# A change to a kernel

A Trainium2 kernel in Tile. Each change is traced through the code before it is run; then its result is given, and at the end why.

## The inputs

From the reference program:

~~~python
D_MODEL = 1024
BATCH = 1
SEQ = 1024
DEPTH = 1
CHUNK = 64
MIX_W = D_MODEL
FOX_W = MIX_W // 2
LRU_W = MIX_W - FOX_W
FOX_HEADS = 8
FOX_HD = FOX_W // FOX_HEADS
LRU_BLOCKS = 8
LRU_BW = LRU_W // LRU_BLOCKS
LRU_C = 8.0
CONV_K = 4
D_FF = 4 * D_MODEL
Q_BLOCK = 128
LN_EPS = 1e-5
DN_ALPHA = (2.0 * DEPTH) ** 0.25
DN_BETA = (8.0 * DEPTH) ** -0.25
Q_OFF = 0
K_OFF = Q_OFF + FOX_W
V_OFF = K_OFF + FOX_W
LX_OFF = V_OFF + FOX_W
LG_OFF = LX_OFF + LRU_W
FG_OFF = LG_OFF + LRU_W
IN_COLS = FG_OFF + FOX_HEADS
kernel_name = "fox_rglru_macaron_deepnorm_block"
_drawn_inputs = setup_inputs
def setup_inputs(seed: int = 0) -> dict:
    key = jax.random.key(seed)
    ks = iter(jax.random.split(key, 32))
    f32 = jnp.float32
    def nrm(shape, scale):
        return jax.random.normal(next(ks), shape, f32) * scale
    d_in, d_ff = D_MODEL ** -0.5, D_FF ** -0.5
    x = jax.random.normal(next(ks), (BATCH, SEQ, D_MODEL), f32)
    w_in = nrm((DEPTH, D_MODEL, IN_COLS), d_in)
    w_in = w_in.at[:, :, V_OFF:V_OFF + FOX_W].multiply(DN_BETA)
    a0 = jax.random.uniform(next(ks), (DEPTH, LRU_W), f32, 0.9, 0.999)
    p = a0 ** (1.0 / LRU_C)
    lru_lambda = jnp.log(p) - jnp.log1p(-p)
    return {
        "x": x,
        "ffn1_w_gate": nrm((DEPTH, D_MODEL, D_FF), d_in),
        "ffn1_w_up": nrm((DEPTH, D_MODEL, D_FF), d_in),
        "ffn1_w_down": nrm((DEPTH, D_FF, D_MODEL), d_ff * DN_BETA),
        "ln1_g": 1.0 + nrm((DEPTH, D_MODEL), 0.02),
        "ln1_b": nrm((DEPTH, D_MODEL), 0.02),
        "w_in": w_in,
        "b_forget": 3.0 + nrm((DEPTH, FOX_HEADS), 0.1),
        "conv_w": nrm((DEPTH, CONV_K, LRU_W), CONV_K ** -0.5),
        "conv_b": nrm((DEPTH, LRU_W), 0.02),
        "rg_wa": nrm((DEPTH, LRU_BLOCKS, LRU_BW, LRU_BW), LRU_BW ** -0.5),
        "rg_ba": nrm((DEPTH, LRU_BLOCKS, LRU_BW), 0.02),
        "rg_wx": nrm((DEPTH, LRU_BLOCKS, LRU_BW, LRU_BW), LRU_BW ** -0.5),
        "rg_bx": nrm((DEPTH, LRU_BLOCKS, LRU_BW), 0.02),
        "lru_lambda": lru_lambda,
        "w_out": nrm((DEPTH, MIX_W, D_MODEL), (MIX_W ** -0.5) * DN_BETA),
        "ln2_g": 1.0 + nrm((DEPTH, D_MODEL), 0.02),
        "ln2_b": nrm((DEPTH, D_MODEL), 0.02),
        "ffn2_w_gate": nrm((DEPTH, D_MODEL, D_FF), d_in),
        "ffn2_w_up": nrm((DEPTH, D_MODEL, D_FF), d_in),
        "ffn2_w_down": nrm((DEPTH, D_FF, D_MODEL), d_ff * DN_BETA),
        "ln3_g": 1.0 + nrm((DEPTH, D_MODEL), 0.02),
        "ln3_b": nrm((DEPTH, D_MODEL), 0.02),
    }
def setup_inputs(seed=0):
    import zlib
    import numpy as np
    out = dict(_drawn_inputs(seed))
    spreads = {}
    factors = {'ln1_g': 2.671,
     'b_forget': 64.0,
     'rg_ba': 30.05,
     'rg_bx': 28.697,
     'ln2_g': 2.831,
     'ln2_b': 2.847,
     'ln3_g': 7.538,
     'ln3_b': 7.769}
    for name, (base, spread) in spreads.items():
        noise = np.random.default_rng([zlib.crc32(name.encode()), seed]).standard_normal(out[name].shape)
        drawn = base * np.exp(spread * noise) if base else spread * noise
        out[name] = __import__('jax').numpy.asarray(drawn.astype(out[name].dtype))
    for name, factor in factors.items():
        out[name] = (out[name] * factor).astype(out[name].dtype)
    return out
~~~

## The kernel

This version passes the check below. Parts that the changes do not touch are left out, as marked.

~~~python
import math
from contextlib import ExitStack, contextmanager
import concourse.bass as bass
import concourse.tile as tile
from concourse import mybir
from concourse._compat import with_exitstack
from concourse.masks import make_identity
F32 = mybir.dt.float32
F32R = mybir.dt.float32r
I32 = mybir.dt.int32
AF = mybir.ActivationFunctionType
ALU = mybir.AluOpType
PSUM = bass.MemoryType.PSUM
DRAM = bass.MemoryType.DRAM
P = 128
D = 1024
T = 1024
FF = 4096
KT = D // P
NT = T // P
H = 512
FOX = 512
HEADS = 8
Q_OFF, K_OFF, V_OFF, LX_OFF, LG_OFF, FG_OFF = 0, 512, 1024, 1536, 2048, 2560
ALPHA = 2.0 ** 0.25
EPS = 1e-5
VW = 256 + 2 * HEADS
GELU_C = math.sqrt(2.0 / math.pi)
def f32(ap):
    return ap.bitcast(F32)
class Block:
    def __init__(self, ctx, tc):
        self.tc, self.nc, self.ctx = tc, tc.nc, ctx
        self.n = 0
        self.A = {}
        def pool(name, bufs=1, **kw):
            return ctx.enter_context(tc.tile_pool(name=name, bufs=bufs, **kw))
        self.const = pool("const")
        self.rawp = pool("rawp", 2)
        self.rowp = pool("rowp", NT)
        self.small = pool("small", 4)
        self.dram = pool("scr", 1, space=DRAM)
        nc = self.nc
        self.ident = self.const.tile([P, P], F32, name="ident")
        make_identity(nc, self.ident)
        self.eps = self.const.tile([P, 1], F32, name="eps")
        nc.vector.memset(self.eps, EPS)
    @contextmanager
    def pool(self, name, bufs=1, **kw):
        with self.tc.tile_pool(name=self.nm(name), bufs=bufs, reuse_waits="tile", **kw) as p:
            yield p
    @contextmanager
    def banks(self):
        with self.pool("bank", 8, space=PSUM) as ps:
            yield lambda: ps.tile([P, H], F32, tag="b", name=self.nm("b"))
    def row(self):
        return self.rowp.tile([P, D], F32, tag="row", name=self.nm("row"))
    def rows(self):
        r = {i: self.row() for j in range(4) for i in (j, j + 4)}
        return [r[i] for i in range(NT)]
    def open_acc(self, src):
        self.acc = self.rows()
        for i in range(NT):
            self.nc.gpsimd.dma_start(self.acc[i], src[i * P:(i + 1) * P, :])
            self.scale_acc(i)
    def scale_acc(self, i):
        self.nc.gpsimd.tensor_scalar(self.acc[i], self.acc[i], ALPHA, 1.0, op0=ALU.mult, op1=ALU.mult)
    @contextmanager
    def psum(self):
        with self.pool("psS", 2, space=PSUM) as self.psS, self.pool("psA", 4, space=PSUM) as self.psA:
            yield
    def nm(self, s):
        self.n += 1
        return f"{s}_{self.n}"
    def s_tile(self):
        return self.psS.tile([P, 2, H], F32, tag="s", name=self.nm("s"))
    def s_banks(self):
        s = self.s_tile()
        return iter([s[:, 0, :], s[:, 1, :]]).__next__
    def a_tile(self):
        return self.psA.tile([P, H], F32, tag="a", name=self.nm("a"))
    def raw(self, shape):
        return self.rawp.tile(shape, F32, tag="raw", name=self.nm("raw"))
    def split(self, src, shape, pool, tag):
        nc = self.nc
        hi = pool.tile(shape, F32R, tag=tag, name=self.nm("hi"))
        lo = pool.tile(shape, F32R, tag=tag, name=self.nm("lo"))
        nc.scalar.copy(hi, src)
        nc.vector.tensor_tensor(lo, src, f32(hi), ALU.subtract)
        return hi, lo
    def split_ws(self, src, k):
        hi, lo = (self.wsp.tile([P, 4 * VW], F32R, tag="ws", name=self.nm("w"))[:, 0:D].rearrange("p (k c) -> p k c", k=k) for _ in range(2))
        self.nc.scalar.copy(hi, src)
        self.nc.vector.tensor_tensor(lo, src, f32(hi), ALU.subtract)
        return hi, lo
    def mm3(self, out, lhs, rhs, first, last):
        mm = self.nc.tensor.matmul
        (ah, al), (bh, bl) = lhs, rhs
        mm(out, ah, bh, start=first, stop=False)
        mm(out, ah, bl, start=False, stop=False)
        mm(out, al, bh, start=False, stop=last)
    def open_xT(self, pool):
        self.xT = [
            tuple(pool.tile([P, KT, H], F32R, name=self.nm(f"xT{half}{part}")) for part in "hl")
            for half in range(2)
        ]
# ... lines 107 to 115 left out
        for pt, k0, k1 in groups:
# ... lines 117 to 122 left out
    def load_gb(self, g, b):
        gb = self.raw([P, 2, D])
        for j, v in enumerate((g, b)):
            self.nc.sync.dma_start(gb[:, j, :], bass.AP(tensor=v.tensor, offset=v.offset, ap=[[0, P], [1, D]]))
        self.nc.gpsimd.tensor_scalar(gb[:, 0, :], gb[:, 0, :], -1.0, 1.0, op0=ALU.mult, op1=ALU.mult)
        return gb
    def layer_norm(self, i, gb):
        nc, v = self.nc, self.nc.vector
        a = self.acc[i]
        st = self.small.tile([P, 2, 6], F32, tag="st", name=self.nm("st"))
        for j in range(2):
            v.bn_stats(st[:, j, :], a[:, j * H:(j + 1) * H])
        s = self.small.tile([P, 8], F32, tag="ln", name=self.nm("ln"))
# ... lines 136 to 146 left out
        else:
            v.scalar_tensor_tensor(a, a, y, gb[:, 1, :], op0=ALU.mult, op1=ALU.add)
    def project(self, out, w, half, wsl=slice(0, P)):
        for k in range(KT):
            self.mm3(out, (w[0][:, k, wsl], w[1][:, k, wsl]), tuple(x[:, k, :] for x in self.xT[half]), k == 0, k == KT - 1)
    def down_tile(self, i, f_tiles, scale, halves=(0, 1)):
        ts = slice(i * P, (i + 1) * P)
        for d in halves:
            ds = slice(d * H, (d + 1) * H)
            pa = self.a_tile()
            for n, (h, w) in enumerate(f_tiles):
                self.mm3(pa, tuple(v[:, ts] for v in h), tuple(v[:, ds] for v in w), n == 0, n == len(f_tiles) - 1)
            self.nc.vector.scalar_tensor_tensor(self.acc[i][:, ds], pa, scale, self.acc[i][:, ds], op0=ALU.mult, op1=ALU.add)
    def down(self, f_tiles, scale, gb=None, after=None):
        for i in range(NT):
            self.down_tile(i, f_tiles, scale)
            if gb is not None:
                self.layer_norm(i, gb)
                if 2 <= i < 6:
                    after(i - 2)
        if gb is not None:
            for i in range(4, NT):
                after(i)
    def open_blocks(self, pool, names):
        for n in names:
            t = tuple(pool.tile([P, KT if n == "1" else 4, H], F32R, name=self.nm("A" + n)) for _ in range(2))
            if n == "1":
                self.A["11"] = tuple(v[:, 0:4, :] for v in t)
                self.A["12"] = tuple(v[:, 4:KT, :] for v in t)
            else:
                self.A[n] = t
    def transposed(self, rows, bank):
        out = []
        for g in range(2):
            pt = bank()
            for k in range(4):
                c = (4 * g + k) * P
                self.nc.tensor.transpose(pt[:, k * P:(k + 1) * P], rows[:, c:c + P], self.ident)
            out.append(pt.rearrange("p (k t) -> p k t", t=P))
        return out
    def block_parts(self, name, j, src, eng=None):
        hi, lo = (t[:, :, j * P:(j + 1) * P] for t in self.A[name])
        self.nc.scalar.copy(hi, src)
        (eng or self.nc.vector).tensor_tensor(lo, src, f32(hi), ALU.subtract)
    def blocks_1(self, j, rows, bank):
        a11, a12 = self.transposed(rows, bank)
        self.block_parts("11", j, a11)
        self.block_parts("12", j, a12)
    def blocks_2(self, j, rows1, rows2, bank, tp):
        nc, v = self.nc, self.nc.vector
        a11, a12 = self.transposed(rows1, bank)
        a21, a22 = self.transposed(rows2, bank)
        t21, t22, s1, s2 = (tp.tile([P, 4, P], F32, tag="t", name=self.nm("t")) for _ in range(4))
        nc.scalar.copy(t21, a21)
        v.tensor_tensor(s1, a22, t21, ALU.add)
        self.block_parts("s1", j, s1)
        v.tensor_tensor(s2, s1, a11, ALU.subtract)
        self.block_parts("s2", j, s2, nc.gpsimd)
        v.tensor_tensor(t22, a12, s2, ALU.subtract)
        self.block_parts("s4", j, t22, nc.gpsimd)
        v.tensor_tensor(t21, a11, t21, ALU.subtract)
        self.block_parts("s3", j, t21, nc.gpsimd)
        self.block_parts("22", j, a22)
    def gate_up(self, wg, wu, h_d, bank, tp, wsp, blocks_2, aside=None):
        nc, v = self.nc, self.nc.vector
        A = self.A
        views = [w.rearrange("(k p) f -> p k f", p=P) for w in (wg, wu)]
        def weights(pair, n, w):
            r = self.raw([P, KT, 2 * P])
            nc.sync.dma_start(r, views[n][:, :, pair * 2 * P:(pair + 1) * 2 * P])
            b11, b12 = r[:, 0:4, 0:P], r[:, 0:4, P:]
            b21, b22 = r[:, 4:KT, 0:P], r[:, 4:KT, P:]
            def parts(src):
                return self.split(src, [P, 4, P], wsp, "ws")
            def less(x, y):
                t = tp.tile([P, 4, P], F32, tag="t", name=self.nm("t"))
                v.tensor_tensor(t, x, y, ALU.subtract)
                return t
            w["11"] = parts(b11)
            if pair == 0:
                w["21"] = parts(b21)
                yield
            t1 = less(b12, b11)
            w["t1"] = parts(t1)
            t2 = less(b22, t1)
            w["t2"] = parts(t2)
            w["22"] = parts(b22)
            w["t3"] = parts(less(b22, b12))
            if pair:
                w["21"] = parts(b21)
            w["t4"] = parts(less(b21, t2))
            yield
        def product(out, w, a):
            for k in range(4):
                self.mm3(out, tuple(t[:, k, :] for t in w), tuple(t[:, k, :] for t in a), k == 0, k == 3)
        def halves(n):
            t = [self.row() for _ in range((n + 1) // 2)]
            return [t[k // 2][:, k % 2 * H:(k % 2 + 1) * H] for k in range(n)]
        class Matrix:
            def __init__(m, w, c):
                m.w, m.c = w, c
                m.p1, m.p5 = halves(2)
            def copy(m, out, n, a):
                x = bank()
                product(x, m.w[n], A[a])
                nc.scalar.copy(out, x)
            def plus(m, out, n, a, y):
                x = bank()
                product(x, m.w[n], A[a])
                v.tensor_tensor(out, x, y, ALU.add)
            def first(m):
                m.copy(m.p1, "11", "11")
            def second(m):
                m.plus(m.c[0], "21", "12", m.p1)
            def others(m):
                (u,), (c11, c12, c21, c22) = halves(1), m.c
                m.copy(m.p5, "t1", "s1")
                m.plus(u, "t2", "s2", m.p1)
                v.tensor_tensor(c12, u, m.p5, ALU.add)
                m.plus(c12, "22", "s4", c12)
                m.plus(u, "t3", "s3", u)
                v.tensor_tensor(c22, u, m.p5, ALU.add)
                yield
                m.plus(c21, "t4", "22", u)
        def silu(g):
            for t in g:
                nc.scalar.activation(t, t, AF.Silu)
        NP = FF // P // 2
        for pair in range(NP):
            wgu = [{}, {}]
            steps = [weights(pair, n, w) for n, w in enumerate(wgu)]
            for x in steps:
                next(x)
            gate = Matrix(wgu[0], None)
            gate.c = g = halves(4)
            if pair:
                h = [self.row() for _ in range(2)]
                up = Matrix(wgu[1], None)
            else:
                up = Matrix(wgu[1], None)
                h = [self.row() for _ in range(2)]
            up.c = [h[n][:, m * H:(m + 1) * H] for m in range(2) for n in range(2)]
            if pair == 0:
                for k, step in enumerate((gate.first, gate.second, up.first, up.second)):
                    step()
                    blocks_2(k)
                for x in steps:
                    next(x)
                for m in (gate, up):
                    list(m.others())
                    if m is gate:
                        silu(g)
            else:
                for m in (gate, up):
                    m.first()
                    for _ in m.others():
                        m.second()
                    if m is gate:
                        silu(g)
            for x, y in zip(up.c, g):
# ... lines 307 to 312 left out
    def down_ffn(self, wd, h_d, ln, after):
# ... lines 314 to 316 left out
        NF = FF // P
        chunks = [[2 * c, 2 * c + 1] for c in range(NF // 2 - 2)] + [list(range(NF - 4, NF))]
        with self.pool("dn_raw", 2) as rp, self.pool("dn_w", 8) as wp, self.pool("dn_h", 10) as hp:
            for chunk in chunks:
                tiles = []
                for f0 in chunk[::2]:
                    pairs = []
                    for src, pool in ((h_v, hp), (wd_v, wp)):
                        own = pool is hp or chunk is chunks[-1]
                        r = rp.tile([P, 2, D], F32, tag="r", name=self.nm("r")) if own else self.raw([P, 2, D])
                        nc.sync.dma_start(r, src[:, f0:f0 + 2, :])
                        pairs.append([self.split(r[:, j, :], [P, D], pool, "p") for j in range(2)])
                    tiles += list(zip(*pairs))
# ... lines 330 to 333 left out
    def log1p_exp_neg_abs(self, pool, x, shape):
        nc = self.nc
        e, z, z2, s = (pool.tile(shape, F32, name=self.nm("lp")) for _ in range(4))
        nc.scalar.activation(e, x, AF.Abs)
        nc.scalar.activation(e, e, AF.Exp, scale=-1.0)
# ... lines 339 to 348 left out
    def mixer_consts(self, conv_w, conv_b, wa, ba, wx, bx, lam, b_forget, w_in):
        nc, c = self.nc, self.const
        self.cw = c.tile([P, 4, 4], F32, name="cw")
        for k in range(4):
            nc.gpsimd.dma_start(self.cw[:, :, k], conv_w[k].rearrange("(c p) -> p c", p=P))
        vecs = []
        for nme, v in (("cb", conv_b), ("hba", ba.rearrange("b j -> (b j)")), ("hbx", bx.rearrange("b j -> (b j)")), ("lam", lam)):
            t = c.tile([P, 4], F32, name=nme)
            nc.gpsimd.dma_start(t, v.rearrange("(c p) -> p c", p=P))
            vecs.append(t)
        self.cb, self.hba, self.hbx, lam_t = vecs
        for t in (self.hba, self.hbx):
            nc.vector.tensor_scalar(t, t, 0.5, None, op0=ALU.mult)
        self.sp2 = c.tile([P, 4], F32, name="sp2")
        self.spm4 = c.tile([P, 4], F32, name="spm4")
        l1p = self.log1p_exp_neg_abs(c, lam_t, [P, 4])
        nc.vector.tensor_scalar(lam_t, lam_t, -1.0, 0.0, op0=ALU.mult, op1=ALU.max)
        nc.vector.tensor_tensor(l1p, l1p, lam_t, ALU.add)
        nc.vector.tensor_scalar(self.sp2, l1p, 2.0, None, op0=ALU.mult)
        nc.vector.tensor_scalar(self.spm4, l1p, -4.0, None, op0=ALU.mult)
        self.gate_src = [w.rearrange("(c two) i j -> two c i j", two=2) for w in (wa, wx)]
        self.gate_raw = c.tile([P, 2, P], F32, name="gate_raw")
        nc.gpsimd.memset(self.gate_raw, 0.0)
        self.bf = c.tile([P, HEADS], F32, name="bf")
        nc.gpsimd.dma_start(self.bf, bass.AP(tensor=b_forget.tensor, offset=b_forget.offset, ap=[[0, P], [1, HEADS]]))
        wr = c.tile([P, KT, HEADS], F32, name="wfr")
        nc.gpsimd.dma_start(wr, w_in.rearrange("(k p) f -> p k f", p=P)[:, :, FG_OFF:FG_OFF + HEADS])
        self.fgz = c.tile([P, NT, HEADS], F32, name="fgz")
        self.wf = wr
        self.tri = c.tile([P, P], F32, name="tri")
        self.ones = c.tile([P, P], F32, name="ones")
        nc.gpsimd.memset(self.ones, 1.0)
        nc.gpsimd.affine_select(self.tri, self.ones, pattern=[[1, P]], compare_op=ALU.is_ge, fill=0.0, base=0, channel_multiplier=-1)
    def gate_w(self, c, tp):
        raw = self.gate_raw
        for n, src in enumerate(self.gate_src):
            for b in range(2):
                self.nc.gpsimd.dma_start(raw[b * 64:(b + 1) * 64, n, b * 64:(b + 1) * 64], src[b, c])
        return self.split(raw, [P, 2, P], tp, "gw")
    def lru(self, c, half, s, tp, mix, state):
        nc, v = self.nc, self.nc.vector
        def tmp(tag, shape=(P, H), dt=F32):
            return tp.tile(list(shape), dt, tag=tag, name=self.nm(tag))
        zx = tp.tile([P, H + 3], F32, tag="zx", name=self.nm("zx"))
        if half == 0:
            v.memset(zx[:, 0:3], 0.0)
        else:
            v.tensor_copy(zx[:, 0:3], state["z"])
        nc.scalar.copy(zx[:, 3:], s[:, 0, :])
        if half == 0:
            state["z"] = self.small.tile([P, 3], F32, tag="zc", name=self.nm("zc"))
            v.tensor_copy(state["z"], zx[:, H:H + 3])
        g = tmp("g")
        nc.scalar.activation(g, s[:, 1, :], AF.Square)
        nc.gpsimd.tensor_scalar(g, g, 0.044715, 1.0, op0=ALU.mult, op1=ALU.add)
        v.tensor_tensor(g, g, s[:, 1, :], ALU.mult)
        nc.scalar.activation(g, g, AF.Tanh, scale=GELU_C)
        v.scalar_tensor_tensor(g, g, 1.0, s[:, 1, :], op0=ALU.add, op1=ALU.mult)
        u = tmp("u")
        v.tensor_scalar(u, zx[:, 3:], self.cw[:, c, 3:4], self.cb[:, c:c + 1], op0=ALU.mult, op1=ALU.add)
        for k in (2, 1, 0):
            v.scalar_tensor_tensor(u, zx[:, k:k + H], self.cw[:, c, k:k + 1], u, op0=ALU.mult, op1=ALU.add)
        uh, ul = tmp("ua", dt=F32R), tmp("ue", dt=F32R)
        nc.scalar.copy(uh, u)
        v.tensor_tensor(ul, u, f32(uh), ALU.subtract)
        gates = []
        for n in range(2):
            pa = self.a_tile()
            self.mm3(pa, tuple(w[:, n, :] for w in state["w"]), (uh, ul), True, True)
            gates.append(pa)
        t, tg, a, e = tmp("t"), tmp("tg"), tmp("ua"), tmp("ue")
        nc.scalar.activation(t, gates[0], AF.Tanh, bias=self.hba[:, c:c + 1], scale=0.5)
        nc.scalar.activation(tg, gates[1], AF.Tanh, bias=self.hbx[:, c:c + 1], scale=0.5)
        nc.scalar.activation(a, t, AF.Exp, bias=self.spm4[:, c:c + 1], scale=self.spm4[:, c:c + 1])
        nc.scalar.activation(t, t, AF.Tanh, bias=self.sp2[:, c:c + 1], scale=self.sp2[:, c:c + 1])
        v.tensor_scalar(a, a, 0.5, 0.5, op0=ALU.mult, op1=ALU.add)
        v.scalar_tensor_tensor(e, t, 1.0, a, op0=ALU.add, op1=ALU.mult)
        v.scalar_tensor_tensor(e, e, 2.0, a, op0=ALU.subtract, op1=ALU.mult)
        v.scalar_tensor_tensor(a, t, 1.0, e, op0=ALU.subtract, op1=ALU.mult)
        v.scalar_tensor_tensor(tg, tg, 1.0, u, op0=ALU.add, op1=ALU.mult)
        v.tensor_tensor(tg, tg, e, ALU.mult)
        nc.scalar.activation(t, t, AF.Sqrt)
        v.tensor_tensor(tg, tg, t, ALU.mult)
        v.tensor_tensor_scan(e, a, tg, 0.0 if half == 0 else state["h"], ALU.mult, ALU.add)
        if half == 0:
            state["h"] = self.small.tile([P, 1], F32, tag="hc", name=self.nm("hc"))
            v.tensor_copy(state["h"], e[:, H - 1:H])
        v.scalar_tensor_tensor(g, g, -0.5, e, op0=ALU.mult, op1=ALU.mult)
        hs = slice(half * H, (half + 1) * H)
        nc.scalar.copy(mix[0][:, hs], g)
        v.tensor_tensor(mix[1][:, hs], g, f32(mix[0][:, hs]), ALU.subtract)
    def forget(self):
        nc, v, c, z = self.nc, self.nc.vector, self.const, self.fgz
        l1p = self.log1p_exp_neg_abs(c, z, [P, NT, HEADS])
        v.scalar_tensor_tensor(z, z, 0.0, l1p, op0=ALU.min, op1=ALU.subtract)
        pre = l1p
        v.memset(pre[:, 0, :], 0.0)
        for i in range(1, NT):
            v.tensor_tensor(pre[:, i, :], pre[:, i - 1, :], z[:, i - 1, :], ALU.add)
        pc = self.a_tile()
        nc.tensor.matmul(pc[:, 0:64], self.tri, z.rearrange("p i h -> p (i h)"), start=True, stop=False)
        nc.tensor.matmul(pc[:, 0:64], self.ones, pre.rearrange("p i h -> p (i h)"), start=False, stop=True)
        v.tensor_copy(z.rearrange("p i h -> p (i h)"), pc[:, 0:64])
        pt = self.a_tile()
        nc.tensor.transpose(pt[0:64, 0:P], z.rearrange("p i h -> p (i h)"), self.ident)
        ct = c.tile([64, P], F32, name="ct")
        v.tensor_copy(ct, pt[0:64, 0:P])
        self.cum_d = self.dram.tile([HEADS, T], F32, name="cum_d")
        for i in range(NT):
            nc.gpsimd.dma_start(self.cum_d[:, i * P:(i + 1) * P], ct[i * HEADS:(i + 1) * HEADS, :])
    def mixer_in(self, w_in):
        nc = self.nc
        wv = w_in.rearrange("(k p) f -> p k f", p=P)
        self.q_d, self.k_d = (self.dram.tile([HEADS, 2, 64, T], F32, name=f"{n}_d") for n in "qk")
        self.v_d = self.dram.tile([HEADS, T, P], F32, name="v_d")
        self.mix_lru = []
        def load(off):
            r = self.raw([P, KT, 2 * P])
            nc.sync.dma_start(r, wv[:, :, off:off + 2 * P])
            return r
        def parts(r, j):
            return self.split_ws(r[:, :, j * P:(j + 1) * P], KT)
        with self.tc.tile_pool(name="lru_t", bufs=1, reuse_waits="tile") as tp, \
                self.tc.tile_pool(name="lru_g", bufs=4, reuse_waits="tile") as gp, \
                self.tc.tile_pool(name="ev", bufs=3, reuse_waits="tile") as ev:
            def lru_half(j, half):
                s = self.s_tile()
                self.project(s[:, 0, :], lw[j][0], half)
                self.project(s[:, 1, :], lw[j][1], half)
                self.lru(2 * cc + j, half, s, tp, mixes[j], states[j])
            def qk_half(j, half):
                s = self.s_tile()
                hs = slice(half * H, (half + 1) * H)
                for n, (w, scale, dst) in enumerate(zip(qw[j], (-0.125, 1.0), (self.q_d, self.k_d))):
                    self.project(s[:, n, :], w, half)
                    hl = [ev.tile([P, H], F32R, tag="ev", name=self.nm("ev")) for _ in range(2)]
                    nc.scalar.activation(hl[0], s[:, n, :], AF.Copy, scale=scale)
                    nc.vector.scalar_tensor_tensor(hl[1], s[:, n, :], scale, f32(hl[0]), op0=ALU.mult, op1=ALU.subtract)
                    h0 = 2 * (2 * cc + j)
                    for l in range(2):
                        nc.sync.dma_start(dst[h0:h0 + 2, l, :, hs], f32(hl[l]))
            def v_tile(i):
                pa = self.a_tile()
                ts = slice((i % 4) * P, (i % 4 + 1) * P)
                xh, xl = (x[:, :, ts] for x in self.xT[i // 4])
                width = VW if cc == 0 else 256
                for k in range(KT):
                    wh, wl = (w[:, k % 4, :] for w in vw[k // 4])
                    nc.tensor.matmul(pa[:, 0:width], xh[:, k, :], wh[:, 0:width], start=k == 0, stop=False)
                    nc.tensor.matmul(pa[:, 0:256], xh[:, k, :], wl[:, 0:256], start=False, stop=False)
                    nc.tensor.matmul(pa[:, 0:width], xl[:, k, :], wh[:, 0:width], start=False, stop=k == KT - 1)
                if cc == 0:
                    z = self.fgz[:, i, :]
                    nc.vector.tensor_tensor(z, pa[:, 256:256 + HEADS], self.bf, ALU.add)
                    nc.vector.tensor_tensor(z, z, pa[:, 256 + HEADS:VW], ALU.add)
                hl = ev.tile([P, 4, 2, 64], F32R, tag="ev", name=self.nm("evv"))
                pv = pa[:, 0:256].rearrange("p (h d) -> p h d", h=4)
                for par in range(2):
                    hi, lo = hl[:, par::2, par, :], hl[:, par::2, 1 - par, :]
                    nc.scalar.copy(hi, pv[:, par::2, :])
                    nc.vector.tensor_tensor(lo, pv[:, par::2, :], f32(hi), ALU.subtract)
                nc.sync.dma_start(self.v_d[4 * cc:4 * cc + 4, i * P:(i + 1) * P].rearrange("h t d -> t h d"),
                                  f32(hl.rearrange("p h l d -> p h (l d)")))
            for cc in range(2):
                lraw = [load(LX_OFF + cc * 256), load(LG_OFF + cc * 256)]
                mixes = [tuple(self.hp.tile([P, T], F32R, tag="h", name=self.nm("mix")) for _ in range(2)) for _ in range(2)]
                states = [{"w": self.gate_w(2 * cc + j, gp)} for j in range(2)]
                lw = [[parts(r, j) for r in lraw] for j in range(2)]
                for half in range(2):
                    lru_half(0, half)
                    lru_half(1, half)
                qraw = [load(Q_OFF + cc * 256), load(K_OFF + cc * 256)]
                qw = []
                for j in range(2):
                    qw.append([parts(r, j) for r in qraw])
                    for half in range(2):
                        qk_half(j, half)
                r = load(V_OFF + cc * 256)
                vw = []
                for g in range(2):
                    ks = slice(4 * g, 4 * g + 4)
                    hi, lo = (self.wsp.tile([P, 4, VW], F32R, tag="ws", name=self.nm("wv")) for _ in range(2))
# ... lines 531 to 541 left out
                self.mix_lru += mixes
    def out_w(self, w_out, row0):
        w = []
        wv = w_out.rearrange("(f p) d -> p f d", p=P)
        for c in range(2):
            r = self.raw([P, 2, D])
            f0 = row0 // P + 2 * c
            self.nc.sync.dma_start(r, wv[:, f0:f0 + 2, :])
            for j in range(2):
                w.append(tuple(t[:, 0, :] for t in self.split_ws(r[:, j:j + 1, :], 1)))
        return w
    def attention(self, w_out, mixp):
# ... lines 554 to 557 left out
        with self.pool("att_p", 3) as pp, self.pool("att_t", 1) as tp, self.pool("att_pt", 6) as ptp, self.pool("att_qk", 2) as qkp:
            def load(h):
                q, kh, kl = (qkp.tile([P, T], F32R, tag=t, name=self.nm(t)) for t in ("q", "kh", "kl"))
                vt = qkp.tile([P, NT, P], F32R, tag="v", name=self.nm("v"))
                cum = qkp.tile([P, T], F32, tag="cum", name=self.nm("cum"))
                nc.sync.dma_start(f32(q), self.q_d[h].rearrange("l d t -> (l d) t"))
                for j in range(2):
                    rows = slice(64 * j, 64 * j + 64)
                    nc.sync.dma_start(f32(kh[rows]), self.k_d[h, 0])
                    nc.sync.dma_start(f32(kl[rows]), self.k_d[h, 1])
                nc.sync.dma_start(f32(vt), self.v_d[h].rearrange("(j p) d -> p j d", p=P))
                row = self.cum_d[h:h + 1, :]
                nc.sync.dma_start(cum, bass.AP(tensor=row.tensor, offset=row.offset, ap=[[0, P], [1, T]]))
                return q, kh, kl, vt, cum
            def probs(h, i):
# ... lines 573 to 582 left out
                p = pp.tile([P, T], F32, tag="p", name=self.nm("p"))
                nc.gpsimd.affine_select(cum[:, ts], cum[:, ts], pattern=[[-1, P]], compare_op=ALU.is_ge, fill=1e30, base=0, channel_multiplier=1)
                m = self.small.tile([P, 4], F32, tag="m", name=self.nm("m"))
# ... lines 586 to 590 left out
            def to_pT(h, i, p):
                if i % 2:
                    pts[h, i // 2] = [tuple(ptp.tile([P, 4, 256], F32R, tag="pt", name=self.nm("pt")) for _ in range(2))
# ... lines 594 to 604 left out
            def values(h, qt):
# ... lines 606 to 618 left out
                if b:
# ... lines 620 to 622 left out
                    if qt == 0 and h < HEADS - 1:
                        for l in range(2):
                            nc.sync.dma_start(mix_d[h // 2][l], f32(mixes[h // 2][l]))
            heads, pts, ps, outs, mixes = {}, {}, {}, {}, {}
            mix_d = [self.dram.tile([2, P, T], F32, name=f"mix{c}_d") for c in range(3)]
            units = [(h, i) for h in range(HEADS) for i in reversed(range(NT))]
            fill = [(i, d) for i in range(NT) for d in range(2)]
            AHEAD = 2
            heads[0] = load(0)
            for n in range(len(units) + AHEAD + 1):
                if n < len(units):
# ... lines 634 to 636 left out
                    if i == NT - 1:
                        if h % 2 == 0:
                            outs[h // 2] = tp.tile([P, T], F32, tag="o", name=self.nm("o"))
                        else:
                            mixes[h // 2] = tuple(mixp.tile([P, T], F32R, tag="h", name=self.nm("mix")) for _ in range(2))
# ... lines 642 to 651 left out
            for c in range(3):
                self.mix_fox.append(tuple(self.hp.tile([P, T], F32R, tag="h", name=self.nm("mix")) for _ in range(2)))
# ... lines 654 to 664 left out
):
    nc = tc.nc
    blk = Block(ctx, tc)
    xf = x[0]
    h_d = [blk.dram.tile([FF // P, P, T], F32, name=f"h{n}_d") for n in range(2)]
    x2_d = blk.dram.tile([T, D], F32, name="x2_d")
    REST = ("s1", "s2", "s4", "s3")
    with blk.pool("xr", side="right") as xr, blk.pool("gu_ws", 16, side="right") as wsp, \
# ... lines 673 to 675 left out
        rows = blk.rows()
# ... lines 677 to 683 left out
        blk.gate_up(ffn1_w_gate[0], ffn1_w_up[0], h_d[0], bank, tp, wsp, lambda j: blk.blocks_2(j, rows[j], rows[j + 4], bank, tp), lambda: blk.mixer_consts(
# ... lines 685 to 698 left out
        wsp = right.enter_context(blk.pool("gu_ws", 16, side="right"))
# ... lines 700 to 702 left out
        def normed(i):
            nc.gpsimd.dma_start(x2_d[i * P:(i + 1) * P, :], blk.acc[i])
            if i < 4:
                blk.blocks_1(i, blk.acc[i], blk.s_banks())
        blk.down(list(zip(blk.mix_fox, w_fox)), 1.0, gb, normed)
        left.close()
    with blk.pool("xl") as xl, blk.pool("gu_t", 4) as tp, blk.banks() as bank:
        blk.open_blocks(xl, REST)
        blk.gate_up(ffn2_w_gate[0], ffn2_w_up[0], h_d[1], bank, tp, wsp, lambda j: blk.blocks_2(j, blk.acc[j], blk.acc[j + 4], bank, tp))
# ... lines 712 to 716 left out
_INS = ['x', 'ffn1_w_gate', 'ffn1_w_up', 'ffn1_w_down', 'ln1_g', 'ln1_b', 'w_in', 'b_forget', 'conv_w', 'conv_b',
        'rg_wa', 'rg_ba', 'rg_wx', 'rg_bx', 'lru_lambda', 'w_out', 'ln2_g', 'ln2_b',
        'ffn2_w_gate', 'ffn2_w_up', 'ffn2_w_down', 'ln3_g', 'ln3_b']
_OUTS = [((1, T, D), 'float32')]
def kernel(**inputs):
# ... lines 722 to 728 left out
    for name in _INS:
        a = _np.ascontiguousarray(inputs[name])
        arrays[f"in_{name}_dram"] = a
        args.append(nc.dram_tensor(f"in_{name}_dram", a.shape, _mybir.dt.from_np(a.dtype), kind="ExternalInput").ap())
    for i, (shape, dtype) in enumerate(_OUTS):
        dt = _mybir.dt.from_np(_np.dtype(dtype))
        args.append(nc.dram_tensor(f"out_{i}_dram", shape, dt, kind="ExternalOutput").ap())
# ... lines 736 to 740 left out
~~~

## The check

Each version is built for the chip and then run in the instruction-level simulator with its race detector on. The run must end, and the outputs must be finite and agree with the reference within bounds. A version can fail by a data race, a semaphore race, a deadlock, NaN or inf, wrong values, a read of memory that it has not written, or a refusal by the build. The simulator fills memory that was never written with NaN and refuses most reads of bytes that still belong to an earlier tile. Tile gives a tile its slot at its first write; tiles of one tag take their slots in the order in which the code first writes them, while other ready work may be reordered; a deadlock over slots is found when the kernel is built.

## Change 1, to the kernel above

~~~diff
--- before.py
+++ after.py
@@ -175,49 +175,61 @@
                 self.A["12"] = tuple(v[:, 4:KT, :] for v in t)
             else:
                 self.A[n] = t
-    def transposed(self, rows, bank):
-        out = []
-        for g in range(2):
-            pt = bank()
-            for k in range(4):
-                c = (4 * g + k) * P
-                self.nc.tensor.transpose(pt[:, k * P:(k + 1) * P], rows[:, c:c + P], self.ident)
-            out.append(pt.rearrange("p (k t) -> p k t", t=P))
-        return out
+    def transposed(self, rows, half, bank):
+        pt = bank()
+        for k in range(4):
+            c = (4 * half + k) * P
+            self.nc.tensor.transpose(pt[:, k * P:(k + 1) * P], rows[:, c:c + P], self.ident)
+        return pt.rearrange("p (k t) -> p k t", t=P)
     def block_parts(self, name, j, src, eng=None):
         hi, lo = (t[:, :, j * P:(j + 1) * P] for t in self.A[name])
         self.nc.scalar.copy(hi, src)
         (eng or self.nc.vector).tensor_tensor(lo, src, f32(hi), ALU.subtract)
     def blocks_1(self, j, rows, bank):
-        a11, a12 = self.transposed(rows, bank)
-        self.block_parts("11", j, a11)
-        self.block_parts("12", j, a12)
-    def blocks_2(self, j, rows1, rows2, bank, tp):
+        for half, name in enumerate(("11", "12")):
+            self.block_parts(name, j, self.transposed(rows, half, bank))
+    def blocks_2(self, rows, bank, tmp):
         nc, v = self.nc, self.nc.vector
-        a11, a12 = self.transposed(rows1, bank)
-        a21, a22 = self.transposed(rows2, bank)
-        t21, t22, s1, s2 = (tp.tile([P, 4, P], F32, tag="t", name=self.nm("t")) for _ in range(4))
-        nc.scalar.copy(t21, a21)
-        v.tensor_tensor(s1, a22, t21, ALU.add)
-        self.block_parts("s1", j, s1)
-        v.tensor_tensor(s2, s1, a11, ALU.subtract)
-        self.block_parts("s2", j, s2, nc.gpsimd)
-        v.tensor_tensor(t22, a12, s2, ALU.subtract)
-        self.block_parts("s4", j, t22, nc.gpsimd)
-        v.tensor_tensor(t21, a11, t21, ALU.subtract)
-        self.block_parts("s3", j, t21, nc.gpsimd)
-        self.block_parts("22", j, a22)
-    def gate_up(self, wg, wu, h_d, bank, tp, wsp, blocks_2, aside=None):
+        r1, r2 = rows[0:4], rows[4:NT]
+        t21, s = [], []
+        for j in range(4):
+            t21.append(tmp())
+            s.append(tmp())
+            nc.scalar.copy(t21[j], self.transposed(r2[j], 0, bank))
+            v.tensor_tensor(s[j], self.transposed(r2[j], 1, bank), t21[j], ALU.add)
+            self.block_parts("s1", j, s[j])
+        yield
+        for j in range(4):
+            v.tensor_tensor(s[j], s[j], self.transposed(r1[j], 0, bank), ALU.subtract)
+            self.block_parts("s2", j, s[j], nc.gpsimd)
+        yield
+        for j in range(4):
+            v.tensor_tensor(s[j], self.transposed(r1[j], 1, bank), s[j], ALU.subtract)
+            self.block_parts("s4", j, s[j], nc.gpsimd)
+        yield
+        for j in range(4):
+            v.tensor_tensor(t21[j], self.transposed(r1[j], 0, bank), t21[j], ALU.subtract)
+            self.block_parts("s3", j, t21[j], nc.gpsimd)
+        yield
+        for j in range(4):
+            self.block_parts("22", j, self.transposed(r2[j], 1, bank))
+        yield
+    def gate_up(self, wg, wu, h_d, rows, bank, tp, wsp, aside=None):
         nc, v = self.nc, self.nc.vector
         A = self.A
         views = [w.rearrange("(k p) f -> p k f", p=P) for w in (wg, wu)]
+        def block(dt=F32):
+            return wsp.tile([P, 4, P], dt, tag="ws", name=self.nm("ws"))
         def weights(pair, n, w):
             r = self.raw([P, KT, 2 * P])
             nc.sync.dma_start(r, views[n][:, :, pair * 2 * P:(pair + 1) * 2 * P])
             b11, b12 = r[:, 0:4, 0:P], r[:, 0:4, P:]
             b21, b22 = r[:, 4:KT, 0:P], r[:, 4:KT, P:]
             def parts(src):
-                return self.split(src, [P, 4, P], wsp, "ws")
+                hi, lo = block(F32R), block(F32R)
+                nc.scalar.copy(hi, src)
+                v.tensor_tensor(lo, src, f32(hi), ALU.subtract)
+                return hi, lo
             def less(x, y):
                 t = tp.tile([P, 4, P], F32, tag="t", name=self.nm("t"))
                 v.tensor_tensor(t, x, y, ALU.subtract)
@@ -225,85 +237,92 @@
             w["11"] = parts(b11)
             if pair == 0:
                 w["21"] = parts(b21)
-                yield
+            yield
             t1 = less(b12, b11)
             w["t1"] = parts(t1)
+            yield
             t2 = less(b22, t1)
             w["t2"] = parts(t2)
+            yield
             w["22"] = parts(b22)
+            yield
             w["t3"] = parts(less(b22, b12))
+            yield
             if pair:
                 w["21"] = parts(b21)
             w["t4"] = parts(less(b21, t2))
             yield
-        def product(out, w, a):
-            for k in range(4):
-                self.mm3(out, tuple(t[:, k, :] for t in w), tuple(t[:, k, :] for t in a), k == 0, k == 3)
         def halves(n):
             t = [self.row() for _ in range((n + 1) // 2)]
             return [t[k // 2][:, k % 2 * H:(k % 2 + 1) * H] for k in range(n)]
         class Matrix:
-            def __init__(m, w, c):
-                m.w, m.c = w, c
+            def __init__(m):
+                m.w = {}
                 m.p1, m.p5 = halves(2)
-            def copy(m, out, n, a):
+            def product(m, n, a):
                 x = bank()
-                product(x, m.w[n], A[a])
-                nc.scalar.copy(out, x)
-            def plus(m, out, n, a, y):
-                x = bank()
-                product(x, m.w[n], A[a])
-                v.tensor_tensor(out, x, y, ALU.add)
-            def first(m):
-                m.copy(m.p1, "11", "11")
-            def second(m):
-                m.plus(m.c[0], "21", "12", m.p1)
-            def others(m):
-                (u,), (c11, c12, c21, c22) = halves(1), m.c
-                m.copy(m.p5, "t1", "s1")
-                m.plus(u, "t2", "s2", m.p1)
-                v.tensor_tensor(c12, u, m.p5, ALU.add)
-                m.plus(c12, "22", "s4", c12)
-                m.plus(u, "t3", "s3", u)
-                v.tensor_tensor(c22, u, m.p5, ALU.add)
-                yield
-                m.plus(c21, "t4", "22", u)
+                for k in range(4):
+                    self.mm3(x, tuple(t[:, k, :] for t in m.w[n]), tuple(t[:, k, :] for t in A[a]), k == 0, k == 3)
+                return x
+            def one(m):
+                nc.scalar.copy(m.p1, m.product("11", "11"))
+            def two(m):
+                v.tensor_tensor(m.c[0], m.product("21", "12"), m.p1, ALU.add)
+            def five(m):
+                (m.u,) = halves(1)
+                nc.scalar.copy(m.p5, m.product("t1", "s1"))
+            def six(m):
+                v.tensor_tensor(m.u, m.product("t2", "s2"), m.p1, ALU.add)
+                v.tensor_tensor(m.c[1], m.u, m.p5, ALU.add)
+            def three(m):
+                v.tensor_tensor(m.c[1], m.product("22", "s4"), m.c[1], ALU.add)
+            def seven(m):
+                v.tensor_tensor(m.u, m.product("t3", "s3"), m.u, ALU.add)
+                v.tensor_tensor(m.c[3], m.u, m.p5, ALU.add)
+            def four(m):
+                v.tensor_tensor(m.c[2], m.product("t4", "22"), m.u, ALU.add)
         def silu(g):
             for t in g:
                 nc.scalar.activation(t, t, AF.Silu)
-        NP = FF // P // 2
-        for pair in range(NP):
-            wgu = [{}, {}]
-            steps = [weights(pair, n, w) for n, w in enumerate(wgu)]
-            for x in steps:
-                next(x)
-            gate = Matrix(wgu[0], None)
-            gate.c = g = halves(4)
-            if pair:
+        for pair in range(FF // P // 2):
+            gate = Matrix()
+            gate.c = halves(4)
+            if pair == 0:
+                up = Matrix()
                 h = [self.row() for _ in range(2)]
-                up = Matrix(wgu[1], None)
             else:
-                up = Matrix(wgu[1], None)
                 h = [self.row() for _ in range(2)]
+                up = Matrix()
             up.c = [h[n][:, m * H:(m + 1) * H] for m in range(2) for n in range(2)]
+            w = [weights(pair, n, m.w) for n, m in enumerate((gate, up))]
             if pair == 0:
-                for k, step in enumerate((gate.first, gate.second, up.first, up.second)):
-                    step()
-                    blocks_2(k)
-                for x in steps:
+                blocks = self.blocks_2(rows, bank, block)
+                for x in w:
                     next(x)
+                gate.one()
+                next(blocks)
+                gate.two()
+                up.one()
+                for x in w:
+                    next(x)
+                up.two()
+                for step in ("five", "six", "three", "seven", "four"):
+                    if step != "four":
+                        next(blocks)
+                        for x in w:
+                            next(x)
+                    for m in (gate, up):
+                        getattr(m, step)()
+                silu(gate.c)
+            else:
+                for x in w:
+                    list(x)
                 for m in (gate, up):
-                    list(m.others())
+                    for step in ("one", "five", "six", "three", "seven", "two", "four"):
+                        getattr(m, step)()
                     if m is gate:
-                        silu(g)
-            else:
-                for m in (gate, up):
-                    m.first()
-                    for _ in m.others():
-                        m.second()
-                    if m is gate:
-                        silu(g)
-            for x, y in zip(up.c, g):
+                        silu(gate.c)
+            for x, y in zip(up.c, gate.c):
                 v.tensor_tensor(x, x, y, ALU.mult)
             for n in range(2):
                 store = nc.gpsimd.dma_start(h_d[2 * pair + n], h[n])
@@ -323,7 +342,7 @@
                     pairs = []
                     for src, pool in ((h_v, hp), (wd_v, wp)):
                         own = pool is hp or chunk is chunks[-1]
-                        r = rp.tile([P, 2, D], F32, tag="r", name=self.nm("r")) if own else self.raw([P, 2, D])
+                        r = rp.tile([P, 8 * VW], F32, tag="r", name=self.nm("r"))[:, 0:2 * D].rearrange("p (f d) -> p f d", f=2) if own else self.raw([P, 2, D])
                         nc.sync.dma_start(r, src[:, f0:f0 + 2, :])
                         pairs.append([self.split(r[:, j, :], [P, D], pool, "p") for j in range(2)])
                     tiles += list(zip(*pairs))
@@ -462,31 +481,29 @@
         self.q_d, self.k_d = (self.dram.tile([HEADS, 2, 64, T], F32, name=f"{n}_d") for n in "qk")
         self.v_d = self.dram.tile([HEADS, T, P], F32, name="v_d")
         self.mix_lru = []
-        def load(off):
-            r = self.raw([P, KT, 2 * P])
-            nc.sync.dma_start(r, wv[:, :, off:off + 2 * P])
-            return r
-        def parts(r, j):
-            return self.split_ws(r[:, :, j * P:(j + 1) * P], KT)
+        def columns(*offs):
+            r = self.raw([P, 2, KT, P])
+            for n, off in enumerate(offs):
+                nc.sync.dma_start(r[:, n], wv[:, :, off:off + P])
+            return [self.split_ws(r[:, n], KT) for n in range(2)]
         with self.tc.tile_pool(name="lru_t", bufs=1, reuse_waits="tile") as tp, \
                 self.tc.tile_pool(name="lru_g", bufs=4, reuse_waits="tile") as gp, \
                 self.tc.tile_pool(name="ev", bufs=3, reuse_waits="tile") as ev:
-            def lru_half(j, half):
+            def lru_half(c, half):
                 s = self.s_tile()
-                self.project(s[:, 0, :], lw[j][0], half)
-                self.project(s[:, 1, :], lw[j][1], half)
-                self.lru(2 * cc + j, half, s, tp, mixes[j], states[j])
-            def qk_half(j, half):
+                self.project(s[:, 0, :], lw[0], half)
+                self.project(s[:, 1, :], lw[1], half)
+                self.lru(c, half, s, tp, mix, state)
+            def qk_half(c, half):
                 s = self.s_tile()
                 hs = slice(half * H, (half + 1) * H)
-                for n, (w, scale, dst) in enumerate(zip(qw[j], (-0.125, 1.0), (self.q_d, self.k_d))):
+                for n, (w, scale, dst) in enumerate(zip(qw, (-0.125, 1.0), (self.q_d, self.k_d))):
                     self.project(s[:, n, :], w, half)
                     hl = [ev.tile([P, H], F32R, tag="ev", name=self.nm("ev")) for _ in range(2)]
                     nc.scalar.activation(hl[0], s[:, n, :], AF.Copy, scale=scale)
                     nc.vector.scalar_tensor_tensor(hl[1], s[:, n, :], scale, f32(hl[0]), op0=ALU.mult, op1=ALU.subtract)
-                    h0 = 2 * (2 * cc + j)
                     for l in range(2):
-                        nc.sync.dma_start(dst[h0:h0 + 2, l, :, hs], f32(hl[l]))
+                        nc.gpsimd.dma_start(dst[2 * c:2 * c + 2, l, :, hs], f32(hl[l]))
             def v_tile(i):
                 pa = self.a_tile()
                 ts = slice((i % 4) * P, (i % 4 + 1) * P)
@@ -507,23 +524,23 @@
                     hi, lo = hl[:, par::2, par, :], hl[:, par::2, 1 - par, :]
                     nc.scalar.copy(hi, pv[:, par::2, :])
                     nc.vector.tensor_tensor(lo, pv[:, par::2, :], f32(hi), ALU.subtract)
-                nc.sync.dma_start(self.v_d[4 * cc:4 * cc + 4, i * P:(i + 1) * P].rearrange("h t d -> t h d"),
+                nc.gpsimd.dma_start(self.v_d[4 * cc:4 * cc + 4, i * P:(i + 1) * P].rearrange("h t d -> t h d"),
                                   f32(hl.rearrange("p h l d -> p h (l d)")))
-            for cc in range(2):
-                lraw = [load(LX_OFF + cc * 256), load(LG_OFF + cc * 256)]
-                mixes = [tuple(self.hp.tile([P, T], F32R, tag="h", name=self.nm("mix")) for _ in range(2)) for _ in range(2)]
-                states = [{"w": self.gate_w(2 * cc + j, gp)} for j in range(2)]
-                lw = [[parts(r, j) for r in lraw] for j in range(2)]
+            for c in range(4):
+                mix = tuple(self.hp.tile([P, T], F32R, tag="h", name=self.nm("mix")) for _ in range(2))
+                self.mix_lru.append(mix)
+                state = {"w": self.gate_w(c, gp)}
+                lw = columns(LX_OFF + c * P, LG_OFF + c * P)
+                qw = None
                 for half in range(2):
-                    lru_half(0, half)
-                    lru_half(1, half)
-                qraw = [load(Q_OFF + cc * 256), load(K_OFF + cc * 256)]
-                qw = []
-                for j in range(2):
-                    qw.append([parts(r, j) for r in qraw])
-                    for half in range(2):
-                        qk_half(j, half)
-                r = load(V_OFF + cc * 256)
+                    lru_half(c, half)
+                    qw = qw or columns(Q_OFF + c * P, K_OFF + c * P)
+                    qk_half(c, half)
+                if c % 2 == 0:
+                    continue
+                cc = c // 2
+                r = self.raw([P, KT, 2 * P])
+                nc.sync.dma_start(r, wv[:, :, V_OFF + cc * 256:V_OFF + (cc + 1) * 256])
                 vw = []
                 for g in range(2):
                     ks = slice(4 * g, 4 * g + 4)
@@ -539,7 +556,6 @@
                     v_tile(i)
                 if cc == 0:
                     self.forget()
-                self.mix_lru += mixes
     def out_w(self, w_out, row0):
         w = []
         wv = w_out.rearrange("(f p) d -> p f d", p=P)
@@ -622,12 +638,12 @@
                     v.tensor_tensor(lo, t[:, cols], f32(hi), ALU.subtract)
                     if qt == 0 and h < HEADS - 1:
                         for l in range(2):
-                            nc.sync.dma_start(mix_d[h // 2][l], f32(mixes[h // 2][l]))
+                            nc.gpsimd.dma_start(mix_d[h // 2][l], f32(mixes[h // 2][l]))
             heads, pts, ps, outs, mixes = {}, {}, {}, {}, {}
             mix_d = [self.dram.tile([2, P, T], F32, name=f"mix{c}_d") for c in range(3)]
             units = [(h, i) for h in range(HEADS) for i in reversed(range(NT))]
             fill = [(i, d) for i in range(NT) for d in range(2)]
-            AHEAD = 2
+            AHEAD = 3
             heads[0] = load(0)
             for n in range(len(units) + AHEAD + 1):
                 if n < len(units):
@@ -681,7 +697,7 @@
                 nc.gpsimd.dma_start(rows[i], xf[i * P:(i + 1) * P, :])
         for j in range(4):
             blk.blocks_1(j, rows[j], bank)
-        blk.gate_up(ffn1_w_gate[0], ffn1_w_up[0], h_d[0], bank, tp, wsp, lambda j: blk.blocks_2(j, rows[j], rows[j + 4], bank, tp), lambda: blk.mixer_consts(
+        blk.gate_up(ffn1_w_gate[0], ffn1_w_up[0], h_d[0], rows, bank, tp, wsp, lambda: blk.mixer_consts(
             conv_w[0], conv_b[0], rg_wa[0], rg_ba[0], rg_wx[0], rg_bx[0], lru_lambda[0], b_forget[0], w_in[0]))
     with blk.psum():
         blk.open_acc(xf)
@@ -708,7 +724,7 @@
         left.close()
     with blk.pool("xl") as xl, blk.pool("gu_t", 4) as tp, blk.banks() as bank:
         blk.open_blocks(xl, REST)
-        blk.gate_up(ffn2_w_gate[0], ffn2_w_up[0], h_d[1], bank, tp, wsp, lambda j: blk.blocks_2(j, blk.acc[j], blk.acc[j + 4], bank, tp))
+        blk.gate_up(ffn2_w_gate[0], ffn2_w_up[0], h_d[1], blk.acc, bank, tp, wsp)
     right.close()
     with blk.psum():
         blk.open_acc(x2_d)
~~~

### Trace

1. Hunks, in order.
- `transposed` takes a `half` and uses one bank per call. `blocks_1` makes two calls.
- `blocks_2` becomes a generator with five yields. Its eight temporaries come from `tmp()`, which is `block` on `wsp` tag "ws" (16 slots), no longer from `tp` tag "t".
- `weights` gains yields. `Matrix` is split into `one` to `seven`, and pair 0 is interleaved with `blocks`. This touches tags "row" (8 slots), "b" (8 banks), "ws" and "t".
- `down_ffn` gives own `r` tiles 8*VW columns and views 2*D of them.
- `mixer_in` loops over `c` in 0..3, with `columns`, one `mix`, one `state`, and q/v stores on the gpsimd queue.
- `attention` stores `mix_d` on gpsimd and sets `AHEAD = 3`.
- Both `gate_up` calls pass `rows` or `blk.acc`.

2. `transposed` and `blocks_1`. Half 0 reads columns 0..511 and half 1 columns 512..1023, as g did. The view is [P, 4, 128], matching `t[:, :, j*P:(j+1)*P]`. Names "11" and "12" get halves 0 and 1, as before.

3. Values in `blocks_2`. With a21 and a22 from rows 4..7: `s = a22 + a21` is s1. Then s - a11 is s2, a12 - s2 is s4, a11 - a21 is s3, and a22 goes to "22". The old code formed the same five. In-place `s[j]` updates follow the block_parts reads that precede them, and Tile orders those. The gpsimd operands are `s[j]`, `t21[j]` and A slices, all SBUF; PSUM sources go only to scalar and vector. Each tensor_tensor has one PSUM input. Legal.

4. Generator counts in pair 0. `weights` yields after 11/21, t1, t2, 22, t3, t4: six. It is advanced once before `one`, once before `up.two`, then at five, six, three and seven: six. `blocks` yields five times and is advanced before `gate.two` and at five, six, three, seven. Every product's inputs exist: five uses t1/s1, six t2/s2, three 22/s4, seven t3/s3, four t4/"22". No StopIteration and no missing key.

5. Tag "ws" in pair 0. The first `next` takes 8 tiles (11 and 21, hi and lo, two matrices) and the blocks take 8, so 16 of 16. t1 needs 4: gate 11 and 21 are freed by the matmuls of `gate.one` and `gate.two`, earlier in the code. t2 needs 4: up 11 and 21 go after `up.two`. "22" takes t1's slots after five, t3 takes t2's after six, t4 takes the "22" slots after three. These releases need only matmuls, so this tag by itself closes.

6. Who holds the "row" slots? `self.rowp = pool("rowp", NT)` has 8 slots. In the first call `rows = blk.rows()` fills all 8 with x; in the second, `blk.acc` is likewise the 8 row tiles. `Matrix()` and `halves` draw from the same tag: `gate.p1` (shared with p5), `gate.c`, `up.p1`, `h`, `u`. Nothing can be written into those until an input row's last accessor is done.

7. When is an input row's last accessor? r1 is read by s2 (half 0), s4 (half 1) and again by s3: `v.tensor_tensor(t21[j], self.transposed(r1[j], 0, bank), t21[j], ALU.subtract)`. r2 is last read by the "22" step. So the first row is released by the s3 transpose for j = 0, which is the fourth `next(blocks)`, made at step "three". The old code made all transposes of rows j and j+4 inside `blocks_2(k)`, freeing two rows after each of `gate.first`, `gate.second`, `up.first`, `up.second`.

8. Can the s3 transposes simply be scheduled ahead of the waiting `p1` write? Tile may reorder ready work, so `nc.scalar.copy(m.p1, ...)` can be postponed. What remains is the bank for the s3 transposes, since tiles of tag "b" are first written in code order. Banks, run by hand from `blk.banks()` with 8 slots:
- `gate.one`: bank taken; its evacuation writes `gate.p1`, which needs a row slot. Held: 1.
- blocks s1: eight transposes, evacuated into `t21[j]`, `s[j]` and A["s1"]. They cycle through the other 7.
- `gate.two`: evacuation needs `m.p1` and a row for `c[0]`. Held: 2.
- `up.one`: needs `up.p1`. Held: 3.
- `up.two`: needs `up.p1` and `h[0]`. Held: 4.
- blocks s2: four transposes through 4 banks.
- `gate.five`, `up.five`: copies into `m.p5`, the other half of the unplaced p tiles. Held: 6.
- blocks s4: four transposes through 2 banks. All r1 rows are still owed to s3.
- `gate.six`, `up.six`: `v.tensor_tensor(m.u, m.product("t2", "s2"), m.p1, ALU.add)` needs `m.u`, a new row, and `m.p1`. Held: 8.
- blocks s3, j = 0: `pt = bank()` needs a ninth.

9. Could any of the eight be evacuated without a row? Targets are p1, c[0], p1, c[0], p5, p5, u, u; every one is a "row" tile, and p5 shares the tile of p1. No target is in another pool. The products themselves are ready: their weights (step 5) and A blocks s1, s2 exist without any row. Even if some product's matmul were delayed, the s3 bank comes after it in tag order, so it could not overtake.

10. So the cycle is: s3 transpose waits for a bank; each bank waits for its evacuation; the evacuation waits for a row; the first row waits for the s3 transpose. Slots are assigned while building, so the build finds it. Left-out lines around the call cannot add slots: the pool sizes `rowp` 8 and `bank` 8 are printed, and eight banks of 2 KiB per partition are all of PSUM, as the Trainium skill's PSUM page gives.

11. Pairs above 0: `list(x)` runs gate's 14 "ws" tiles, then up's 14; the old single `next` did the same in the same order. Product order one, five, six, three, seven, two, four equals the old one. Here the previous pair's rows are freed by its own products and stores.

12. `down_ffn`: the wider tile adds 512 bytes per slot, 1 KiB over two slots; only the viewed 2048 columns are written and read. Small growth.

13. `mixer_in`: `columns` fills both n of `r`, and `split_ws` takes [P, KT, 128], 1024 columns. q/k destinations `2*c:2*c+2` equal the old `h0`. V is loaded at odd c with `cc = c // 2`, and `forget` runs once. `mix_lru` order is c = 0..3, as before. The rest of the V loading is partly left out.

14. `attention`: the queue changes keep Tile's tracked dependencies. `AHEAD = 3` meets `att_p` with 3 buffers; the deciding lines are left out, so no finding.

15. Weighing: arithmetic, keys and operands hold. The row and bank cycle in pair 0 of the first `gate_up` does not depend on timing and is met while building. The forecast is a deadlock over slots.

Verdict before the run: it deadlocks (chance of passing: 5 in 100).

### Result

The version deadlocked.

~~~text
DeadlockException: Deadlock detected!
Tile row_34_178 (needed by I-217, InstTensorCopy from kernel.py::268) is waiting for a slot of tag 'row' of pool 'rowp' (bufs=8); all of that tag's slots are held by row_18_106, row_19_107, row_20_108, row_21_109, row_22_110, row_23_111, row_24_112, row_25_113.
Tile b_100_480 (needed by I-481, InstMatmult from kernel.py::182) is waiting for a slot of tag 'b' of pool 'bank_5' (bufs=8); all of that tag's slots are held by b_50_204, b_67_282, b_68_296, b_75_322, b_87_381, b_89_396, b_98_450, b_99_465.
Tile ws_133_668 (needed by I-670, InstTensorCopy from kernel.py::230) is waiting for a slot of tag 'ws' of pool 'gu_ws_2' (bufs=16); all of that tag's slots are held by ws_105_514, ws_106_515, ws_108_520, ws_109_521, ws_117_582, ws_118_583, ws_120_588, ws_121_589, ws_51_218, ws_55_234, ws_59_250, ws_63_266, ws_94_442, ws_95_443, ws_96_446, ws_97_447.
Tile raw_192_960 (needed by I-961, InstDMACopy from kernel.py::225) is waiting for a slot of tag 'raw' of pool 'rawp' (bufs=2); all of that tag's slots are held by raw_132_666, raw_151_704.
Tile t_154_710 (needed by I-711, InstTensorTensor from kernel.py::235) is waiting for a slot of tag 't' of pool 'gu_t_4' (bufs=4); all of that tag's slots are held by t_135_672, t_138_678, t_143_688, t_148_698.
If the tiles on a line above must be live at the same time, raise bufs= for their tag or give some of them another tag.
  line 752, in kernel: with _tile.TileContext(nc) as tc:
~~~

## Trying a fix

Steps 6 to 10 found this fault. `row_34_178`, needed by I-217, is the tile of `gate.p1`; `row_18_106` to `row_25_113` are the inputs; `b_100_480` is the s3 bank behind eight waiting products. A repair must release r1 without another bank, so the s2 bank should serve s3 too.

~~~diff
--- before.py
+++ after.py
@@ -201,5 +201,7 @@
         yield
         for j in range(4):
-            v.tensor_tensor(s[j], s[j], self.transposed(r1[j], 0, bank), ALU.subtract)
+            a11 = self.transposed(r1[j], 0, bank)
+            v.tensor_tensor(s[j], s[j], a11, ALU.subtract)
+            v.tensor_tensor(t21[j], a11, t21[j], ALU.subtract)
             self.block_parts("s2", j, s[j], nc.gpsimd)
         yield
@@ -209,5 +211,4 @@
         yield
         for j in range(4):
-            v.tensor_tensor(t21[j], self.transposed(r1[j], 0, bank), t21[j], ALU.subtract)
             self.block_parts("s3", j, t21[j], nc.gpsimd)
         yield
~~~

The s4 transposes, passing through two free banks, now release r1. Its four rows serve `gate.p1`, `gate.c[0]`, `up.p1` and `h[0]`, draining six banks. Products six and three then hold four, leaving four for "22", which releases r2 for the last four rows. Five yields and the "ws" count stay. The main risk is a hidden fault elsewhere, such as `AHEAD = 3` with three `att_p` buffers, whose deciding lines are left out. Chance of passing: 75 in 100.

The patched version passed the check.

The patched version passed, which bears out the cycle: the lines that differ take away the bank that s3 asked for while eight products held all the others; `AHEAD = 3` passed only with the rest, and nothing was run on a chip. The patch cures the fault, giving up only s3's own transposes. "A repair must release r1" is false: making "22" from the half that s1 already transposes would release `r2` first, and by the count of step 8 would serve as well; that version was not run.

## Why change 1 failed

The deciding rule comes from the text of the check: tiles of one tag are first written in code order, so a bank asked for late cannot overtake banks held by earlier products. Before the change, each `blocks_2(k)` made the last reads of two input rows right after one product, so rows came free before the banks ran out.

On a chip. The build stops while the instructions are being ordered, so no program exists and nothing reaches a chip.

The trace in hindsight. The forecast was right, and step 8 decided it. Step 5 has one false statement: "t4 takes the "22" slots after three". The message shows `ws_94_442` to `ws_97_447` ("22") and `ws_117_582` to `ws_121_589` (t4) held together, beside t3's four and the four `t21` tiles, 16 in all; room came from slots such as those of `s[j]`, spent after s4. The step's closing, that this tag by itself closes, still holds. Two other sentences are too wide, though nothing rests on the excess. In step 3, a `tensor_tensor` in `block_parts` on `s[j]` or `t21[j]` has no PSUM input, not one. In step 7, the old code also transposed rows 0 to 3 in `blocks_1`, before `gate_up`; the last reads are as the step gives them. The result bears out the claim of step 10 about pool sizes: the message gives `bufs=8` for both tags. Step 14, which made no finding, and part of step 13 rested on left-out lines; the patched version passed with both hunks in place, so no second fault was hidden there from this check.

To carry over. When steps that write new tiles are interleaved with reads of input tiles of the same tag, find the first read that frees an input's slot. Count the slots of any other tag, such as PSUM banks, that are held before that read by results waiting for such a slot. If the count reaches that other tag's `bufs`, and the read needs a slot of that tag for itself, it cannot get one.
